# A change to a kernel

A Trainium2 kernel in Tile. Each change is traced through the code before it is run; then its result is given, and at the end why.

## The inputs

From the reference program:

~~~python
D_MODEL = 1024
BATCH = 1
SEQ = 1024
DEPTH = 1
GRID_W = 64
N_HEADS = 8
HEAD_DIM = 64
ATTN_W = N_HEADS * HEAD_DIM
NA_WIN_H = 8
NA_WIN_W = 16
SSM_W = 512
SSM_GROUP = 16
SSM_GROUPS = SSM_W // SSM_GROUP
SSM_STATE = 64
N_DIR = 2
DT_MIN = 1e-3
DT_MAX = 1e-1
LAMBDA_RE_MAX = -1e-4
N_BRANCH = 2
IN_COLS = 3 * ATTN_W + SSM_W + N_BRANCH * D_MODEL
D_FF = 2816
PLE_DIM = 256
RMS_EPS = 1e-6
kernel_name = "hybrid_natten_s5_macaron_block"
~~~

The reference program's inputs, by name, type and shape:

~~~text
x: float32 [1, 1024, 1024]
p: float32 [1, 1, 1024, 256]
ffn1_norm: float32 [1, 1024]
ffn1_w_gate: float32 [1, 1024, 2816]
ffn1_w_up: float32 [1, 1024, 2816]
ffn1_w_down: float32 [1, 2816, 1024]
mix_norm: float32 [1, 1024]
w_in: float32 [1, 1024, 4096]
na_rpb: float32 [1, 8, 15, 31]
ssm_lam_re: float32 [1, 2, 32, 64]
ssm_lam_im: float32 [1, 2, 32, 64]
ssm_log_dt: float32 [1, 2, 32]
ssm_b_re: float32 [1, 2, 32, 64, 16]
ssm_b_im: float32 [1, 2, 32, 64, 16]
ssm_c_re: float32 [1, 2, 32, 16, 64]
ssm_c_im: float32 [1, 2, 32, 16, 64]
ssm_d: float32 [1, 512]
ssm_glu_w: float32 [1, 512, 512]
ssm_glu_b: float32 [1, 512]
w_attn_out: float32 [1, 512, 1024]
w_ssm_out: float32 [1, 512, 1024]
w_out: float32 [1, 1024, 1024]
ffn2_norm: float32 [1, 1024]
ffn2_w_gate: float32 [1, 1024, 2816]
ffn2_w_up: float32 [1, 1024, 2816]
ffn2_w_down: float32 [1, 2816, 1024]
ple_norm: float32 [1, 1024]
ple_w_gate: float32 [1, 1024, 1024]
ple_w_proj: float32 [1, 256, 1024]
final_norm: float32 [1024]
~~~

## The kernel

This version passes the check below.

~~~python
import math
from contextlib import ExitStack, nullcontext
import concourse.bass as bass
import concourse.tile as tile
from concourse import mybir
from concourse._compat import with_exitstack
F32 = mybir.dt.float32
F32R = mybir.dt.float32r
I32 = mybir.dt.int32
AF = mybir.ActivationFunctionType
ALU = mybir.AluOpType
PSUM = bass.MemoryType.PSUM
DRAM = bass.MemoryType.DRAM
P = 128
SEQ = 1024
HT = 512
NF = 22
NK = 8
NH = 8
GRID = 64
L = 8
NCH = SEQ // L
NPAIR = 16
NPD = 32
XP = 2 * (NCH + 1)
XR = NPAIR * XP
KC0 = (0, 8, 24, 40)
KNC = (24, 32, 32, 24)
KVAR = (0, 1, 1, 2)
KF0 = (8, 0, 0, 0)
NEG = -1.0e30
PRI = 300
@with_exitstack
def encoder_block(ctx, tc, I, out):
    nc = tc.nc
    V, A, G, T = nc.vector, nc.scalar, nc.gpsimd, nc.tensor
    sb = ctx.enter_context(tc.tile_pool(name="sb", bufs=1))
    ps = ctx.enter_context(tc.tile_pool(name="ps", bufs=8, space=PSUM))
    dr = ctx.enter_context(tc.tile_pool(name="dr", bufs=1, space=DRAM))
    def const(name, shape, dt=F32):
        return sb.tile(shape, dt, name=name)
    def tl(tag, bufs, shape, dt=F32, name=None):
        return sb.tile(shape, dt, tag=tag, bufs=bufs, name=name or tag)
    BUFS = dict(x=32, st=3, w=12, hid=12, tmp=4)
    def tx(name):
        return tl("x", BUFS["x"], [P, HT], F32R, name)
    def tst(name="st"):
        return tl("st", BUFS["st"], [P, 1024], F32, name)
    def tw(name, shape=(P, 1024), dt=F32R):
        return tl("w", BUFS["w"], list(shape), dt, name)
    def thid(name, shape=(P, HT), dt=F32R):
        return tl("hid", BUFS["hid"], list(shape), dt, name)
    def tmp(name, shape=(P, HT), dt=F32):
        return tl("tmp", BUFS["tmp"], list(shape), dt, name)
    late = {"pool": None}
    def tmq(name, shape=(P, HT)):
        if late["pool"] is None:
            return tmp(name, shape)
        return late["pool"].tile(list(shape), F32, tag="tmq", bufs=8, name=name)
    def bank(name):
        return ps.tile([P, HT], F32, tag="ps", name=name)
    def dtile(name, shape):
        return dr.tile(list(shape), F32, name=name)
    gains = const("gains", [P, 5, NK])
    nc.sync.dma_start(gains, I["gains"])
    ones = const("ones", [P, P])
    V.memset(ones, 1.0 / SEQ)
    eps = const("eps", [P, 1])
    V.memset(eps, 1.0e-6)
    ident = const("ident", [P, P])
    glub = const("glub", [P, 4])
    h_d = dtile("h_d", [P, NK * SEQ])
    u_d = dtile("u_d", [NPD, P, NCH])
    v_d = dtile("v_d", [SEQ, 512])
    o_d = dtile("o_d", [512, SEQ])
    g_d = dtile("g_d", [16, P, SEQ])
    y_d = dtile("y_d", [NPD, P, NCH])
    y2_d = dtile("y2_d", [512, SEQ])
    f_d = dtile("f_d", [NPAIR, P, 512])
    e_d = dtile("e_d", [NPD, P, 384])
    side = {"gen": None, "wait": 0}
    def start(gen):
        side["gen"], side["wait"] = gen, next(gen, None)
        if side["wait"] is None:
            side["gen"] = None
    def tick():
        if side["gen"] is None:
            return
        side["wait"] -= 1
        if side["wait"] <= 0:
            gen, side["gen"] = side["gen"], None
            w = next(gen, None)
            if w is not None:
                side["gen"], side["wait"] = gen, w
    def drain():
        gen, side["gen"] = side["gen"], None
        if gen is not None:
            for _ in gen:
                pass
    def split(hi, lo, src, eng=V):
        A.copy(hi, src)
        return eng.tensor_tensor(lo, src, hi.bitcast(F32), ALU.subtract)
    def loadw(src, eng=V):
        st = tst("wst")
        nc.sync.dma_start(st, src)
        hi, lo = tw("wh"), tw("wl")
        split(hi, lo, st, eng)
        return hi, lo
    def mm3(o, w, wsl, x, first, last):
        (wh, wl), (xh, xl) = w, x
        T.matmul(o, lhsT=wh[:, wsl], rhs=xh, start=first, stop=False)
        T.matmul(o, lhsT=wh[:, wsl], rhs=xl, start=False, stop=False)
        T.matmul(o, lhsT=wl[:, wsl], rhs=xh, start=False, stop=last)
    def ksl(k):
        return slice(k * P, (k + 1) * P)
    def hsl(t):
        return slice(t * HT, (t + 1) * HT)
    whole = {}
    def new_h():
        hb = tl("h", 1, [P, 2 * XR], F32, "hbuf")
        whole["h"] = hb[:, 0:2 * NK * HT].rearrange("p (j t c) -> p j t c", t=2, c=HT)
        return [[hb[:, (2 * j + t) * HT:(2 * j + t + 1) * HT] for t in range(2)] for j in range(NK)]
    mark = {}
    def behind():
        return tc.issue_after(mark["ins"]) if "ins" in mark else nullcontext()
    class Norm:
        def __init__(self, h, t):
            self.h, self.t, self.acc, self.rest, self.n = h, t, None, None, HT
        def add(self, j, eng=G, last=False):
            if last:
                self.rest = tmq("sq", [P, self.n])
                A.activation(self.rest, self.h[j][self.t], AF.Square)
            elif self.acc is None:
                self.acc = thid("acc", [P, self.n], F32)
                A.activation(self.acc, self.h[j][self.t], AF.Square)
            else:
                sq = tmq("sq", [P, self.n])
                A.activation(sq, self.h[j][self.t], AF.Square)
                eng.tensor_tensor(self.acc, self.acc, sq, ALU.add)
        def stat(self, r=None):
            m = bank("ms")[:, 0:self.n]
            T.matmul(m, lhsT=ones, rhs=self.acc, start=True, stop=self.rest is None)
            if self.rest is not None:
                T.matmul(m, lhsT=ones, rhs=self.rest, start=False, stop=True)
            q = tmq("rq", [P, self.n])
            r = thid("rs", [P, self.n], F32) if r is None else r
            A.activation(r, m, AF.Abs_reciprocal_sqrt, bias=eps)
            V.tensor_tensor(q, r, r, ALU.mult)
            V.scalar_tensor_tensor(q, m, eps, q, ALU.add, ALU.mult)
            V.tensor_scalar(q, q, -0.5, 1.5, ALU.mult, ALU.add)
            V.tensor_tensor(r, r, q, ALU.mult)
            self.r = r
        def apply(self, gi, res, every, pool=()):
            for j in range(NK):
                xn = tmq("xn")
                with behind():
                    V.scalar_tensor_tensor(xn, self.h[j][self.t], gains[:, gi, j:j + 1], self.r, ALU.mult, ALU.mult)
                hi, lo = tx("xh"), tx("xl")
                split(hi, lo, xn, G if j in pool else V)
                res.append((hi, lo))
                yield every
    def down(h, t, ws, hid, scale, post=None, leads=(1,) * NK):
        n = len(ws)
        m0 = 0
        for lead in leads:
            os_ = [bank("dn") for _ in range(lead)]
            for i in range(n):
                for m, o in enumerate(os_, m0):
                    mm3(o, ws[i], ksl(m), hid[i, t], i == 0, i == n - 1)
                    tick()
            with tc.high_priority(offset=PRI):
                for m, o in enumerate(os_, m0):
                    V.scalar_tensor_tensor(h[m][t], o, scale, h[m][t], ALU.mult, ALU.add)
            if post is not None:
                for m in range(m0, m0 + lead):
                    post(m)
            m0 += lead
    def down_norm(h, scale, gi, store=None):
        xn = [[], []]
        na, nb = Norm(h, 0), Norm(h, 1)
        def post_a(m):
            na.add(m)
            if store is not None:
                store(m, 0)
        def post_b(m):
            nb.add(m, V if m % 2 else G)
            if store is not None:
                store(m, 1)
        def first():
            yield 11
            na.stat()
            yield 2
            yield from na.apply(gi, xn[0], 2, range(8))
        def second(wait):
            yield wait
            nb.stat()
            yield 1
            yield from nb.apply(gi, xn[1], 1, (1, 3, 5, 7))
        def half(t, ws, hid):
            if t == 0:
                down(h, 0, ws, hid, scale, post_a, (6, 2))
                start(first())
            else:
                down(h, 1, ws, hid, scale, post_b, (6, 2))
                drain()
        return xn, half, second
    def after(n, fn):
        def gen():
            yield n
            fn()
        return gen()
    def chain(*gens):
        for g in gens:
            yield from g
    def ffn(h, xn, wg, wu, wd, first_side, rest_side, last, W0=None, r=None):
        pend = None
        for f0 in range(0, NF, 2):
            hid, W, ws = {}, [], []
            for i in range(2):
                W.append(W0 if f0 + i == 0 and W0 is not None else (loadw(wg[f0 + i]), loadw(wu[f0 + i])))
            if f0 == 0:
                start(first_side)
            for i in range(2):
                ws.append(loadw(wd[f0 + i]))
            for t in range(2):
                for i in range(2):
                    a, b = bank("ga"), bank("up")
                    ab = ((a, W[i][0]), (b, W[i][1]))
                    order = [(o, w, k) for o, w in ab for k in range(NK)]
                    if f0 + t + i == 0:
                        order.sort(key=lambda v: v[2])
                    for o, w, k in order:
                        mm3(o, w, ksl(k), xn[t][k], k == 0, k == NK - 1)
                        tick()
                    with tc.high_priority(offset=PRI):
                        s, pr = tmp("silu"), tmp("prod")
                        if r is None:
                            A.activation(s, a, AF.Silu)
                            V.tensor_tensor(pr, s, b, ALU.mult)
                        else:
                            V.tensor_tensor(s, a, r[t], ALU.mult)
                            V.tensor_tensor(pr, b, r[t], ALU.mult)
                            A.activation(s, s, AF.Silu)
                            V.tensor_tensor(pr, s, pr, ALU.mult)
                        hid[i, t] = (thid("ph"), thid("pl"))
                        mark["ins"] = split(*hid[i, t], pr).ins
                    if pend is not None:
                        down(h, 0, *pend, 0.5)
                        down(h, 1, *pend, 0.5)
                        pend = None
                if f0 == NF - 2:
                    if t == 0:
                        drain()
                    last(t, ws, hid)
            pend = (ws, hid)
            if f0 == 0:
                drain()
                if rest_side is not None:
                    start(rest_side)
    gen = {}
    vecs = []
    def c32(name):
        if not vecs:
            big = thid("pvec", [P, 16, NPD], F32)
            vecs.extend(big[:, i] for i in range(16))
        return vecs.pop()
    def gconst(name, shape):
        return gp.tile(list(shape), F32, name="g_" + name)
    def exp_parts(x, nm):
        k, r, q = c32(nm + "k"), c32(nm + "r"), c32(nm + "q")
        ki = c32(nm + "i").bitcast(I32)
        V.tensor_scalar(x, x, -87.3, 88.0, ALU.max, ALU.min)
        V.tensor_scalar(k, x, 1.4426950408889634, None, ALU.mult)
        V.tensor_scalar(k, k, 12582912.0, None, ALU.add)
        V.tensor_scalar(k, k, -12582912.0, None, ALU.add)
        V.scalar_tensor_tensor(r, k, -0.693359375, x, ALU.mult, ALU.add)
        V.scalar_tensor_tensor(r, k, 2.12194440054690583e-4, r, ALU.mult, ALU.add)
        V.tensor_scalar(q, r, 1.0 / 40320.0, None, ALU.mult)
        for n in range(7, 0, -1):
            V.scalar_tensor_tensor(q, q, 1.0 / math.factorial(n), r, ALU.add, ALU.mult)
        V.tensor_scalar(k, k, 127.0, None, ALU.add)
        V.tensor_copy(ki, k)
        V.tensor_scalar(ki, ki, 23, None, ALU.logical_shift_left)
        return ki.bitcast(F32), q
    def gen_params():
        prm = gconst("prm", [P, 3, NPD])
        nc.sync.dma_start(prm, I["ssm_p"])
        nc.sync.dma_start(ident, I["ident"])
        nc.sync.dma_start(glub, I["glub"])
        lr, li, ld = prm[:, 0], prm[:, 1], prm[:, 2]
        s, q = exp_parts(ld, "d")
        dt = c32("dt")
        V.tensor_tensor(dt, s, q, ALU.mult)
        V.tensor_tensor(dt, dt, s, ALU.add)
        V.tensor_scalar(lr, lr, -1.0e-4, None, ALU.min)
        xr, y = c32("xr"), c32("y")
        V.tensor_tensor(xr, lr, dt, ALU.mult)
        V.tensor_tensor(y, li, dt, ALU.mult)
        s, q = exp_parts(xr, "e")
        e, em1 = c32("e"), c32("em1")
        V.tensor_tensor(q, s, q, ALU.mult)
        V.tensor_tensor(e, q, s, ALU.add)
        V.tensor_scalar(em1, s, -1.0, None, ALU.add)
        V.tensor_tensor(em1, em1, q, ALU.add)
        k = c32("kk")
        V.tensor_scalar(k, y, 1.0 / (2.0 * math.pi), None, ALU.mult)
        V.tensor_scalar(k, k, 12582912.0, None, ALU.add)
        V.tensor_scalar(k, k, -12582912.0, None, ALU.add)
        for c in (-6.28125, -0.0019350051879882812, -3.0199159819e-7):
            V.scalar_tensor_tensor(y, k, c, y, ALU.mult, ALU.add)
        V.tensor_scalar(y, y, -3.1415925, 3.1415925, ALU.max, ALU.min)
        hpi = gconst("hpi", [P, 1])
        V.memset(hpi, math.pi / 2.0)
        s2, c2 = c32("s2"), c32("c2")
        A.activation(s2, y, AF.Sin, scale=0.5)
        A.activation(c2, y, AF.Sin, scale=0.5, bias=hpi)
        cm1, cs, sn = c32("cm1"), c32("cs"), c32("sn")
        V.scalar_tensor_tensor(cm1, s2, -2.0, s2, ALU.mult, ALU.mult)
        V.scalar_tensor_tensor(sn, s2, 2.0, c2, ALU.mult, ALU.mult)
        V.tensor_scalar(cs, cm1, 1.0, None, ALU.add)
        pw = tst("pw")[:, 0:(L + 1) * 2 * NPD].rearrange("p (n r g) -> p n r g", r=2, g=NPD)
        V.memset(pw[:, 0, 0], 1.0)
        V.memset(pw[:, 0, 1], 0.0)
        V.tensor_tensor(pw[:, 1, 0], e, cs, ALU.mult)
        V.tensor_tensor(pw[:, 1, 1], e, sn, ALU.mult)
        nr, den = c32("nr"), c32("den")
        V.tensor_tensor(nr, em1, cs, ALU.mult)
        V.tensor_tensor(nr, nr, cm1, ALU.add)
        ni = pw[:, 1, 1]
        t0, t1 = c32("t0"), c32("t1")
        V.tensor_tensor(den, lr, lr, ALU.mult)
        V.tensor_tensor(t0, li, li, ALU.mult)
        V.tensor_tensor(den, den, t0, ALU.add)
        V.reciprocal(den, den)
        fr, fi = gconst("fr", [P, NPD]), gconst("fi", [P, NPD])
        V.tensor_tensor(fr, nr, lr, ALU.mult)
        V.tensor_tensor(t0, ni, li, ALU.mult)
        V.tensor_tensor(fr, fr, t0, ALU.add)
        V.tensor_tensor(fr, fr, den, ALU.mult)
        V.tensor_tensor(fi, ni, lr, ALU.mult)
        V.tensor_tensor(t1, nr, li, ALU.mult)
        V.tensor_tensor(fi, fi, t1, ALU.subtract)
        V.tensor_tensor(fi, fi, den, ALU.mult)
        tq = thid("tq", [P, 4, NPD], F32)
        n = 1
        while n < L:
            a0, a1 = pw[:, 1:n + 1, 0], pw[:, 1:n + 1, 1]
            b0 = pw[:, n:n + 1, 0].broadcast_to([P, n, NPD])
            b1 = pw[:, n:n + 1, 1].broadcast_to([P, n, NPD])
            d0, d1 = pw[:, n + 1:2 * n + 1, 0], pw[:, n + 1:2 * n + 1, 1]
            tt = tq[:, 0:n]
            V.tensor_tensor(d0, a0, b0, ALU.mult)
            V.tensor_tensor(tt, a1, b1, ALU.mult)
            V.tensor_tensor(d0, d0, tt, ALU.subtract)
            V.tensor_tensor(d1, a0, b1, ALU.mult)
            V.tensor_tensor(tt, a1, b0, ALU.mult)
            V.tensor_tensor(d1, d1, tt, ALU.add)
            n *= 2
        pg = gconst("pg", [P, 2, NPD, L])
        pe = gconst("pe", [P, 2, NPD, L + 1])
        for ri in range(2):
            for d in range(2):
                src = pw[:, :, ri, d::2].rearrange("p n g -> p g n")
                for n in range(L + 1):
                    r = n if d == 0 else L - n
                    G.tensor_copy(pe[:, ri, d::2, r:r + 1], src[:, :, n:n + 1])
                    if n < L:
                        s_ = L - 1 - n if d == 0 else n
                        G.tensor_copy(pg[:, ri, d::2, s_:s_ + 1], src[:, :, n:n + 1])
        rho = const("rho", [P, 2, NPD])
        V.tensor_copy(rho[:, 0], pw[:, L, 0])
        V.tensor_copy(rho[:, 1], pw[:, L, 1])
        rhoi = const("rhoi", [P, 2, NPD])
        V.tensor_copy(rhoi[:, 0], pw[:, L, 1])
        V.tensor_scalar(rhoi[:, 1], pw[:, L, 1], -1.0, None, ALU.mult)
        gen.update(fr=fr, fi=fi, pg=pg, pe=pe, rho=rho, rhoi=rhoi)
        dk = gconst("dk", [32, NPAIR])
        dm = gconst("dm", [32, 16])
        nc.sync.dma_start(dk, I["ssm_d"])
        nc.sync.dma_start(dm, I["dmask"])
        gen.update(dk=dk, dm=dm)
    def gen_pair(pr):
        pd = slice(2 * pr, 2 * pr + 2)
        bc = gp.tile([P, 4, 2, 16], F32, tag="bc", bufs=1, name="bc")
        nc.sync.dma_start(bc, I["ssm_bc"][pr])
        bb = gp.tile([P, 2, 2, 16], F32, tag="bb", bufs=1, name="bb")
        t16 = gp.tile([P, 2, 16], F32, tag="t16", bufs=1, name="t16")
        fr = gen["fr"][:, pd].unsqueeze(2).broadcast_to([P, 2, 16])
        fi = gen["fi"][:, pd].unsqueeze(2).broadcast_to([P, 2, 16])
        def cmul(o0, o1, a0, a1, b0, b1, t, neg=False):
            G.tensor_tensor(o0, a0, b0, ALU.mult)
            G.tensor_tensor(t, a1, b1, ALU.mult)
            G.tensor_tensor(o0, o0, t, ALU.subtract)
            G.tensor_tensor(o1, a0, b1, ALU.mult)
            G.tensor_tensor(t, a1, b0, ALU.mult)
            if neg:
                G.tensor_tensor(o1, o1, t, ALU.add)
                G.tensor_scalar(o1, o1, -1.0, None, ALU.mult)
            else:
                G.tensor_tensor(o1, o1, t, ALU.add)
        cmul(bb[:, 0], bb[:, 1], fr, fi, bc[:, 0], bc[:, 1], t16)
        gm = gp.tile([P, 2, 2, L, 16], F32, tag="gm", bufs=1, name="gm")
        tg = gp.tile([P, 2, L + 1, 16], F32, tag="tg", bufs=1, name="tg")
        def pb(k, ri, n):
            return gen[k][:, ri, pd].unsqueeze(3).broadcast_to([P, 2, n, 16])
        def ib(ap, n):
            return ap.unsqueeze(2).broadcast_to([P, 2, n, 16])
        cmul(gm[:, 0], gm[:, 1], pb("pg", 0, L), pb("pg", 1, L), ib(bb[:, 0], L), ib(bb[:, 1], L), tg[:, :, 0:L])
        em = gp.tile([P, 2, 2, L + 1, 16], F32, tag="em", bufs=1, name="em")
        cmul(em[:, 0], em[:, 1], pb("pe", 0, L + 1), pb("pe", 1, L + 1), ib(bc[:, 2], L + 1), ib(bc[:, 3], L + 1), tg, neg=True)
        for g in range(2):
            for r in range(2):
                for d in range(2):
                    n0 = 1 - d
                    nc.sync.dma_start(e_d[2 * pr + g, r * 64:(r + 1) * 64, (1 + d) * P:(2 + d) * P],
                                      em[g * 64:(g + 1) * 64, r, d, n0:n0 + L].rearrange("p n o -> p (n o)"))
        bd = gp.tile([P, 2, 2, 32], F32, tag="bd", bufs=1, name="bd")
        G.memset(bd, 0.0)
        G.tensor_copy(bd[0:64, :, :, 0:16], bb[0:64])
        G.tensor_copy(bd[64:128, :, :, 16:32], bb[64:128])
        return lambda: gen_pair_products(pr, gm, em, bd)
    def gen_pair_products(pr, gm, em, bd):
        tp = bank("tp")
        for d in range(2):
            for ri in range(2):
                T.transpose(tp[:, (2 * d + ri) * P:(2 * d + ri + 1) * P],
                            gm[:, ri, d].rearrange("p s i -> p (s i)"), ident)
        fm = tst("fm")[:, 0:512]
        for d in range(2):
            A.copy(fm[:, d * 256:(d + 1) * 256].rearrange("p (g r q) -> p g r q", g=2, r=2),
                   tp[:, d * 256:(d + 1) * 256].rearrange("p (r g q) -> p g r q", g=2, r=2))
        nc.scalar.dma_start(f_d[pr], fm)
        kp = bank("kp")
        for d, (o, lag) in enumerate(((128, 0), (0, 1))):
            for ri in range(2):
                T.matmul(kp[0:32, o:o + P], lhsT=bd[:, ri, d],
                         rhs=em[:, ri, d, lag:lag + L].rearrange("p n o -> p (n o)"),
                         start=(ri == 0), stop=(ri == 1))
        ka = gp.tile([32, 240], F32, tag="ka", bufs=1, name="ka")
        V.tensor_copy(ka[:, 0:128], kp[0:32, 0:128])
        V.tensor_copy(ka[:, 128:240], kp[0:32, 144:256])
        V.tensor_tensor(ka[:, 112:128], ka[:, 112:128], kp[0:32, 128:144], ALU.add)
        V.scalar_tensor_tensor(ka[:, 112:128], gen["dm"], gen["dk"][:, pr:pr + 1], ka[:, 112:128], ALU.mult, ALU.add)
        for s in range(L):
            nc.sync.dma_start(e_d[2 * pr:2 * pr + 2, s * 16:(s + 1) * 16, 0:P],
                              ka[:, (L - 1 - s) * 16:(L - 1 - s) * 16 + P])
    gp_cm = tc.tile_pool(name="gp", bufs=1)
    gp = gp_cm.__enter__()
    h = new_h()
    rr = [gp.tile([P, HT], F32, name=f"rr{t}") for t in range(2)]
    n0 = [Norm(h, 0), Norm(h, 1)]
    xg = [[], []]
    def scaled(t, j):
        hi, lo = tx("xh"), tx("xl")
        A.activation(hi, h[j][t], AF.Copy, scale=gains[:, 0, j:j + 1])
        V.scalar_tensor_tensor(lo, h[j][t], gains[:, 0, j:j + 1], hi.bitcast(F32), ALU.mult, ALU.subtract)
        xg[t].append((hi, lo))
        n0[t].add(j)
    W0 = [loadw(I["wg1"][0])]
    for j in range(NK):
        nc.sync.dma_start(h[j][0], I["xT"][ksl(j), hsl(0)])
        scaled(0, j)
        if j == 0:
            W0.append(loadw(I["wu1"][0]))
    for j in range(NK):
        nc.sync.dma_start(h[j][1], I["xT"][ksl(j), hsl(1)])
    def early():
        yield 14
        n0[0].stat(rr[0])
        for j in range(NK):
            scaled(1, j)
        yield 26
        n0[1].stat(rr[1])
    def gen_all():
        gen_params()
        yield 30
        for pr in range(NPAIR):
            fin = gen_pair(pr)
            yield 30
            fin()
            yield 26
    def store_h(m, t):
        nc.scalar.dma_start(h_d[:, (2 * m + t) * HT:(2 * m + t + 1) * HT], h[m][t])
    u, last, u_second = down_norm(h, 0.5, 1, store_h)
    ffn(h, xg, I["wg1"], I["wu1"], I["wd1"], early(), gen_all(), last, W0, rr)
    gp_cm.__exit__(None, None, None)
    win = I["win"]
    ap_cm = tc.tile_pool(name="ap", bufs=1)
    ap_ = ap_cm.__enter__()
    def proj(w, t, name):
        o = bank(name)
        for k in range(NK):
            mm3(o, w, ksl(k), u[t][k], k == 0, k == NK - 1)
            tick()
        return o
    X = tl("h", 1, [P, 2 * XR], F32, "X")
    Xt = X[:, 0:1]
    xten, xoff, xps = Xt.tensor, Xt.offset, Xt.ap[0]
    def xap(off, dims):
        return bass.AP(tensor=xten, offset=xoff + off, ap=[list(xps)] + [list(d) for d in dims])
    Xv = X.rearrange("p (r g n) -> p r g n", r=2, g=NPAIR)
    def load_u(pr):
        ut = thid("ut", [P, 2, NCH], F32)
        nc.sync.dma_start(ut, u_d[2 * pr:2 * pr + 2].rearrange("g p c -> p g c"))
        return ut
    def inject_load(pr):
        fm = thid("fmi", [P, HT], F32)
        nc.sync.dma_start(fm, f_d[pr])
        return load_u(pr), fm
    def inject(pr, ut, fm):
        o = bank("inj")
        for g in range(2):
            for d in range(2):
                T.matmul(o[:, (2 * g + d) * NCH:(2 * g + d + 1) * NCH], lhsT=fm[:, (2 * d + g) * P:(2 * d + g + 1) * P],
                         rhs=ut[:, g], start=True, stop=True)
        for g in range(2):
            for r in range(2):
                dst = Xv[g * 64:(g + 1) * 64, r, pr, 1:1 + 2 * NCH]
                src = o[r * 64:(r + 1) * 64, g * 256:(g + 1) * 256]
                if g == r:
                    A.copy(dst, src)
                else:
                    V.tensor_copy(dst, src)
    def coef(k):
        return gen[k].rearrange("p r (g d) -> p r g d", d=2)
    rr0 = coef("rho")[:, 0:1].broadcast_to([P, 2, NPAIR, 2])
    rri = coef("rhoi")
    sc1 = const("sc1", [P, 2, NPAIR, 2])
    sc2 = const("sc2", [P, 2, NPAIR, 2])
    scan = {"c": 0}
    def scan_steps(n):
        for c in range(scan["c"], min(scan["c"] + n, NCH)):
            def at(off, r=None):
                dims = [[XP, NPAIR], [257 - 2 * off, 2]]
                if r is None:
                    return xap(off, [[XR, 2]] + dims)
                return xap(off + r * XR, dims)
            V.tensor_tensor(sc1, at(c), rr0, ALU.mult)
            V.tensor_tensor(sc2, at(c), rri, ALU.mult)
            V.tensor_tensor(sc1, sc1, at(c + 1), ALU.add)
            V.tensor_tensor(at(c + 1, 0), sc1[:, 0], sc2[:, 1], ALU.add)
            V.tensor_tensor(at(c + 1, 1), sc1[:, 1], sc2[:, 0], ALU.add)
            scan["c"] = c + 1
    def ssm_out(pr):
        ms = []
        for g in range(2):
            em = thid("emi", [P, 4, NCH], F32)
            nc.sync.dma_start(em[:, 0:3].rearrange("p a b -> p (a b)"), e_d[2 * pr + g])
            nc.sync.dma_start(em[:, 3], u_d[2 * pr + g])
            ms.append(em)
        xs = tw("xs", [P, 2, 2, NCH], F32)
        for g in range(2):
            for r in range(2):
                for d in range(2):
                    sd = Xv[g * 64:(g + 1) * 64, r, pr, d * (NCH + 2):d * (NCH + 2) + NCH]
                    (A.copy if g == r else V.tensor_copy)(xs[r * 64:(r + 1) * 64, g, d], sd)
        def go():
            o = bank("yo")
            for g in range(2):
                oo = o[:, g * NCH:(g + 1) * NCH]
                T.matmul(oo, lhsT=ms[g][:, 0], rhs=ms[g][:, 3], start=True, stop=False)
                for d in range(2):
                    T.matmul(oo, lhsT=ms[g][:, 1 + d], rhs=xs[:, g, d], start=False, stop=(d == 1))
            ys = tmp("ys", [P, 2, NCH])
            A.copy(ys, o[:, 0:2 * NCH].rearrange("p (g c) -> p g c", g=2))
            nc.scalar.dma_start(y_d[2 * pr:2 * pr + 2].rearrange("g p c -> p g c"), ys)
        return go
    rowm = const("rowm", [P, 2, 12])
    colm = const("colm", [P, 3, 32])
    nc.sync.dma_start(rowm, I["rowm"])
    nc.sync.dma_start(colm, I["colm"])
    vdr = v_d.rearrange("(r c) d -> r c d", c=GRID)
    qkv = {}
    vld, tabs = {}, {}
    def qk_proj(hp, wq, wk):
        qs, kh, kl = [], [], []
        for t in range(2):
            o = proj(wq, t, "q")
            for i in range(2):
                if t == 0:
                    qs.append(tw("qs"))
                src = o[i * 64:(i + 1) * 64].rearrange("p (r b c) -> p r b c", r=8, b=4)
                hs, ls = slice(i * 64, (i + 1) * 64), slice((1 - i) * 64, (2 - i) * 64)
                def view(sl):
                    return qs[i][sl, hsl(t)].rearrange("p (b r c) -> p r b c", b=4, r=8)
                A.copy(view(hs), src)
                V.tensor_tensor(view(ls), src, view(hs).bitcast(F32), ALU.subtract)
        for t in range(2):
            o = proj(wk, t, "k")
            for i in range(2):
                if t == 0:
                    kh.append(tw("kh"))
                    kl.append(tw("kl"))
                hs, ls = slice(i * 64, (i + 1) * 64), slice((1 - i) * 64, (2 - i) * 64)
                A.activation(kh[i][hs, hsl(t)], o[hs], AF.Copy, scale=0.125)
                A.activation(kh[i][ls, hsl(t)], o[hs], AF.Copy, scale=0.125)
                for s_ in (hs, ls):
                    V.scalar_tensor_tensor(kl[i][s_, hsl(t)], o[hs], 0.125, kh[i][hs, hsl(t)].bitcast(F32),
                                           ALU.mult, ALU.subtract)
        for i in range(2):
            qkv[2 * hp + i] = (qs[i], kh[i], kl[i])
    def load_v(hd, cb):
        n = 4 * KNC[cb]
        vf = tmp("vf", [P, 4, 64])
        for g in range(4):
            nc.sync.dma_start(vf[0:n, g],
                              vdr[4 * g:4 * g + 4, KC0[cb]:KC0[cb] + KNC[cb], hd * 64:(hd + 1) * 64])
        hl = thid("vhl", [P, 2, 4, 64])
        A.copy(hl[0:n, 0], vf[0:n])
        V.tensor_tensor(hl[0:n, 1], vf[0:n], hl[0:n, 0].bitcast(F32), ALU.subtract)
        vld[hd, cb] = hl
    def make_tabs(hd, rb):
        bt = ap_.tile([P, 12, 32], F32, tag="bt", bufs=1, name="bt")
        e0 = 4 - 4 * rb
        nc.sync.dma_start(bt.rearrange("p r c -> p (r c)"), I["rpbw"][hd, :, e0 * 32:(e0 + 12) * 32])
        row = tmp("row", [P, 12, 32])
        G.tensor_tensor(row, bt,
                        rowm[:, rb].unsqueeze(2).broadcast_to([P, 12, 32]), ALU.add)
        res = []
        for v in range(3):
            n, f0 = (24, 32, 24)[v], (8, 0, 0)[v]
            tb = ap_.tile([P, 12, 32], F32, tag="tb", bufs=3, name="tb")
            G.tensor_tensor(tb[:, :, 0:n], row[:, :, f0:f0 + n],
                            colm[:, v, f0:f0 + n].unsqueeze(1).broadcast_to([P, 12, n]), ALU.add)
            res.append(tb)
        tabs[hd, rb] = res
    def attn_scores(hd, rb, cb):
        q, kh, kl = qkv[hd]
        n = KNC[cb]
        nk = 12 * n
        qv = q[:, rb * HT + cb * P:rb * HT + (cb + 1) * P]
        def kv(kt):
            return kt.rearrange("p (r c) -> p r c", c=GRID)[:, 4 * rb:4 * rb + 12, KC0[cb]:KC0[cb] + n]
        s3 = bank("s")[:, 0:nk].rearrange("p (r c) -> p r c", c=n)
        T.matmul(s3, lhsT=qv, rhs=kv(kh), start=True, stop=False)
        T.matmul(s3, lhsT=qv, rhs=kv(kl), start=False, stop=True)
        sm = ap_.tile([P, 384], F32, tag="sm", bufs=3, name="sm")[:, 0:nk]
        st = ap_.tile([P, 4], F32, tag="stat", bufs=4, name="stat")
        V.tensor_tensor_reduce(out=sm.rearrange("p (r c) -> p r c", c=n), in0=s3,
                               in1=tabs[hd, rb][KVAR[cb]][:, :, 0:n], scale=-1.0, scalar=3.0e38,
                               op0=ALU.add, op1=ALU.min, accum_out=st[:, 0:1])
        A.activation(sm, sm, AF.Exp, bias=st[:, 0:1], scale=-1.0, accum_out=st[:, 1:2])
        V.reciprocal(st[:, 2:3], st[:, 1:2])
        G.tensor_scalar(sm, sm, st[:, 2:3], None, ALU.mult)
        return sm
    def attn_turn(cb, sm):
        kp = 4 * KNC[cb]
        tp = bank("pt")
        for g in range(3):
            T.transpose(tp[0:kp, ksl(g)], sm[:, g * kp:(g + 1) * kp], ident)
        ph = ap_.tile([P, 384], F32R, tag="ph", bufs=2, name="pth")
        pl = ap_.tile([P, 384], F32R, tag="pl", bufs=2, name="ptl")
        A.copy(ph[0:kp], tp[0:kp, 0:384])
        V.tensor_tensor(pl[0:kp], tp[0:kp, 0:384], ph[0:kp].bitcast(F32), ALU.subtract)
        return ph, pl
    def attn_values(hd, rb, cb, O, ph, pl):
        kp = 4 * KNC[cb]
        hl = vld[hd, cb]
        oo = O[0:64, ksl(cb)]
        for g in range(3):
            vh, vl = hl[0:kp, 0, rb + g], hl[0:kp, 1, rb + g]
            T.matmul(oo, lhsT=vh, rhs=ph[0:kp, ksl(g)], start=(g == 0), stop=False)
            T.matmul(oo, lhsT=vh, rhs=pl[0:kp, ksl(g)], start=False, stop=False)
            T.matmul(oo, lhsT=vl, rhs=ph[0:kp, ksl(g)], start=False, stop=(g == 2))
        if cb == 3:
            ot = tmp("ot")
            A.copy(ot[0:64].rearrange("p (r b c) -> p b r c", r=8, b=4),
                   O[0:64].rearrange("p (b r c) -> p b r c", b=4, r=8))
            nc.scalar.dma_start(o_d[hd * 64:(hd + 1) * 64, hsl(rb)], ot[0:64])
    ydr = y_d.rearrange("g (t o) c -> g o t c", o=16)
    glu = {}
    def glu_load(m):
        yt = tst("yt")
        yv = yt.rearrange("p (t c) -> p t c", t=L)
        for g in range(8):
            nc.sync.dma_start(yv[g * 16:(g + 1) * 16], ydr[8 * m + g])
        yg = tw("yg", dt=F32)
        A.activation(yg, yt, AF.Gelu_apprx_tanh)
        glu[m] = yg
    def glu_split(t):
        glu["x"] = []
        for m in range(4):
            hi, lo = thid("yh"), thid("yl")
            split(hi, lo, glu[m][:, hsl(t)])
            glu["x"].append((hi, lo))
    def glu_w(m):
        st = tmp("wgs")
        nc.sync.dma_start(st, I["wglu"][m])
        hi, lo = thid("wgh"), thid("wgl")
        split(hi, lo, st)
        glu.setdefault("w", []).append((hi, lo))
    def glu_out(m, t):
        o = bank("glu")
        wm = glu["w"].pop(0)
        if 4 * t + m < 6:
            glu_w((m + 2) % 4)
        for k in range(4):
            mm3(o, wm, ksl(k), glu["x"][k], k == 0, k == 3)
        sg = tmp("sg")
        A.activation(sg, o, AF.Sigmoid, bias=glub[:, m:m + 1])
        V.tensor_tensor(sg, sg, glu[m][:, hsl(t)], ALU.mult)
        nc.scalar.dma_start(y2_d[ksl(m), hsl(t)], sg)
    stored = set()
    def mixer_side():
        yield from u_second(14)
        yield 8
        for r in range(2):
            V.memset(Xv[:, r, :, 0:1], 0.0)
            V.memset(Xv[:, r, :, XP - 1:XP], 0.0)
        ld = {}
        for pr in range(NPAIR):
            if pr in (0, 8):
                while pr // 4 not in stored:
                    yield 1
                yield 8
                ld[pr] = inject_load(pr)
                yield 8
            if pr % 8 < 7:
                ld[pr + 1] = inject_load(pr + 1)
            inject(pr, *ld.pop(pr))
            yield 3
        while 0 not in qkv:
            scan_steps(1)
            yield 1
        units = [(hd, rb, cb) for hd in range(NH) for rb in range(2) for cb in range(4)]
        n = len(units)
        for cb in range(4):
            load_v(0, cb)
        make_tabs(0, 0)
        scan_steps(4)
        yield 4
        sms, pts, O = {}, {}, {}
        so = {}
        SO = 49
        for j in range(n + 3):
            if j < n:
                hd, rb, cb = units[j]
                while hd not in qkv:
                    yield 1
                if cb == 0 and j > 0:
                    make_tabs(hd, rb)
                sms[j] = attn_scores(hd, rb, cb)
            if 0 <= j - 2 < n:
                pts[j - 2] = attn_turn(units[j - 2][2], sms.pop(j - 2))
            if 0 <= j - 3 < n:
                hd, rb, cb = units[j - 3]
                if cb == 0:
                    O[hd, rb] = bank("O")
                attn_values(hd, rb, cb, O[hd, rb], *pts.pop(j - 3))
                if rb == 1 and hd + 1 < NH:
                    load_v(hd + 1, cb)
            scan_steps(2)
            if j >= SO:
                p = j - SO
                if p == 0:
                    scan_steps(NCH)
                if p < NPAIR:
                    so[p] = ssm_out(p)
                if 0 <= p - 2 < NPAIR:
                    so.pop(p - 2)()
            yield 4 if j < SO else 3
        yield 4
        for m in range(4):
            glu_load(m)
        glu_w(0)
        glu_w(1)
        yield 12
        for t in range(2):
            glu_split(t)
            yield 4
            for m in range(4):
                glu_out(m, t)
                yield 4
    start(mixer_side())
    def gate_tile(w, m, t):
        o = proj(w, t, "gt")
        gs = tmp("gs")
        A.copy(gs, o)
        nc.sync.dma_start(g_d[m, :, hsl(t)], gs)
    for m0 in range(0, 4, 2):
        W = [loadw(win[12 + m0]), loadw(win[13 + m0])]
        Wx = [loadw(win[16]), loadw(win[17])] if m0 == 0 else []
        su = [tst("su"), tst("su")]
        for t in range(2):
            for i in range(2):
                o = proj(W[i], t, "sin")
                A.copy(su[i].rearrange("p (s c) -> p c s", s=L)[:, t * 64:(t + 1) * 64, :],
                       o.rearrange("p (c s) -> p c s", s=L))
            for i, w in enumerate(Wx):
                gate_tile(w, i, t)
        for i in range(2):
            for g in range(8):
                nc.sync.dma_start(u_d[8 * (m0 + i) + g].rearrange("(s i) c -> i s c", s=L),
                                  su[i][g * 16:(g + 1) * 16].rearrange("i (s c) -> i s c", s=L))
            stored.add(m0 + i)
    Wv = [loadw(I["wv"][i]) for i in range(4)]
    for tt in range(NK):
        o = bank("v")
        t, c0 = tt // 4, (tt % 4) * P
        for k in range(NK):
            wh, wl = (w[:, hsl(k % 2)] for w in Wv[k // 2])
            xh, xl = (x[:, c0:c0 + P] for x in u[t][k])
            T.matmul(o, lhsT=xh, rhs=wh, start=(k == 0), stop=False)
            T.matmul(o, lhsT=xh, rhs=wl, start=False, stop=False)
            T.matmul(o, lhsT=xl, rhs=wh, start=False, stop=(k == NK - 1))
            tick()
        vs = tmp("vs")
        A.copy(vs, o)
        nc.scalar.dma_start(v_d[tt * P:(tt + 1) * P, :], vs)
    def load_br(t):
        res = ([], [])
        for b in range(2):
            for k in range(4):
                st = tmp("br")
                hi, lo = tx("bh"), tx("bl")
                if b == 0:
                    nc.sync.dma_start(st, o_d[ksl(k), hsl(t)])
                    split(hi, lo, st)
                else:
                    nc.sync.dma_start(st.rearrange("p (s c) -> p s c", s=L),
                                      y2_d[ksl(k)].rearrange("p (s c) -> p s c", s=L)[:, :, t * 64:(t + 1) * 64])
                    sv = st.rearrange("p (s c) -> p c s", s=L)
                    hv, lv = (x.rearrange("p (c s) -> p c s", s=L) for x in (hi, lo))
                    split(hv, lv, sv)
                res[b].append((hi, lo))
        return res
    gm = 2
    for hp in range(4):
        wq, wk = loadw(win[hp]), loadw(win[4 + hp])
        w = loadw(win[16 + gm])
        qk_proj(hp, wq, wk)
        n = 2 if hp < 3 else 6
        for i in range(n):
            wn = loadw(win[17 + gm]) if i < n - 1 else None
            for t in range(2):
                gate_tile(w, gm, t)
            gm += 1
            w = wn
    W = [loadw(win[16 + m]) for m in (14, 15)]
    for i in range(2):
        gate_tile(W[i], 14 + i, 0)
    drain()
    oy = [load_br(0)]
    for i in range(2):
        gate_tile(W[i], 14 + i, 1)
    oy.append(load_br(1))
    ap_cm.__exit__(None, None, None)
    late["pool"] = ctx.enter_context(tc.tile_pool(name="lt", bufs=1))
    h = new_h()
    for t in range(2):
        for j in range(NK):
            nc.sync.dma_start(h[j][t], h_d[:, (2 * j + t) * HT:(2 * j + t + 1) * HT])
    xn, last, second = down_norm(h, 1.0, 2)
    pend = None
    for m0 in range(0, NK, 2):
        W = [loadw(I["was"][m0 + i]) for i in range(2)]
        ws = [loadw(I["wout"][m0 + i]) for i in range(2)]
        hid = {}
        for t in range(2):
            for i in range(2):
                m = m0 + i
                os_, gts = [], []
                for b in range(2):
                    gt = tmp("gt")
                    nc.sync.dma_start(gt, g_d[8 * b + m, :, hsl(t)])
                    A.activation(gt, gt, AF.Sigmoid)
                    o = bank("br")
                    for k in range(4):
                        mm3(o, W[i], ksl(4 * b + k), oy[t][b][k], k == 0, k == 3)
                        tick()
                    os_.append(o)
                    gts.append(gt)
                with tc.high_priority(offset=PRI):
                    for o, gt in zip(os_, gts):
                        V.tensor_tensor(gt, o, gt, ALU.mult)
                    V.tensor_tensor(gts[0], gts[0], gts[1], ALU.add)
                    hid[i, t] = (thid("mh"), thid("ml"))
                    mark["ins"] = split(*hid[i, t], gts[0]).ins
                if pend is not None:
                    down(h, 0, *pend, 1.0)
                    down(h, 1, *pend, 1.0)
                    pend = None
            if m0 == NK - 2:
                last(t, ws, hid)
        pend = (ws, hid)
    pn, last, p_second = down_norm(h, 0.5, 3)
    ffn(h, xn, I["wg2"], I["wu2"], I["wd2"], second(14), None, last)
    start(p_second(8))
    phl = {}
    for k in range(2):
        st = tst("pst")
        nc.sync.dma_start(st, I["pT"][ksl(k)])
        hi, lo = tw("pph"), tw("ppl")
        split(hi, lo, st)
        for t in range(2):
            phl[k, t] = (hi[:, hsl(t)], lo[:, hsl(t)])
    wpp = [loadw(I["wpp"][i]) for i in range(2)]
    QT = HT // 2
    parts = [(0, 0, HT), (1, 0, QT), (1, QT, HT)]
    class Fin(Norm):
        def __init__(self, part):
            t, c0, c1 = parts[part]
            self.h = [[hj[t][:, c0:c1]] for hj in h]
            self.t, self.acc, self.rest, self.n = 0, None, None, c1 - c0
            self.osl = slice(t * HT + c0, t * HT + c1)
    fin = [Fin(i) for i in range(3)]
    def embed(m, part, w):
        t, c0, c1 = parts[part] if part < 3 else (1, 0, HT)
        n = c1 - c0
        a, b = bank("pg")[:, 0:n], bank("pp")[:, 0:n]
        for k in range(2):
            mm3(b, wpp[m // 4], ksl((m % 4) * 2 + k), [x[:, c0:c1] for x in phl[k, t]], k == 0, k == 1)
            tick()
        for k in range(NK):
            mm3(a, w, ksl(k), [x[:, c0:c1] for x in pn[t][k]], k == 0, k == NK - 1)
            tick()
        s = tmp("ps", [P, n])
        hm = h[m][t][:, c0:c1]
        A.activation(s, a, AF.Sigmoid)
        V.tensor_tensor(s, s, b, ALU.mult)
        V.tensor_tensor(hm, hm, s, ALU.add)
        for i in ((1, 2) if part == 3 else (part,)):
            fin[i].add(m, V if m >= NK - 2 else G, m == NK - 1 and part == 2)
    def finish(part):
        f = fin[part]
        f.stat()
        for j in range(NK):
            if j < 3:
                G.tensor_tensor(f.h[j][0], f.h[j][0], f.r, ALU.mult)
            else:
                V.scalar_tensor_tensor(f.h[j][0], f.h[j][0], gains[:, 4, j:j + 1], f.r, ALU.mult, ALU.mult)
        t, c0, c1 = parts[part]
        for j0, j1 in ((3, 5), (0, 2), (5, 7), (2, 3), (7, 8)):
            nc.sync.dma_start(out.rearrange("(j p) c -> p j c", p=P)[:, j0:j1, f.osl], whole["h"][:, j0:j1, t, c0:c1])
    w0 = [loadw(I["wpg"][m]) for m in range(2)]
    for part in (0, 3):
        for m in range(2):
            embed(m, part, w0[m])
    drain()
    for m in range(2, NK - 2):
        w = loadw(I["wpg"][m])
        for part in (0, 3):
            embed(m, part, w)
    w0 = [loadw(I["wpg"][m]) for m in range(NK - 2, NK)]
    for part in range(3):
        for j in range(3):
            A.activation(fin[part].h[j][0], fin[part].h[j][0], AF.Copy, scale=gains[:, 4, j:j + 1])
        for m in range(2):
            embed(NK - 2 + m, part, w0[m])
        drain()
        if part < 2:
            start(after((16, 13)[part], lambda part=part: finish(part)))
    finish(2)
def _layout(x, p, ffn1_norm, ffn1_w_gate, ffn1_w_up, ffn1_w_down, mix_norm, w_in, na_rpb,
            ssm_lam_re, ssm_lam_im, ssm_log_dt, ssm_b_re, ssm_b_im, ssm_c_re, ssm_c_im,
            ssm_d, ssm_glu_w, ssm_glu_b, w_attn_out, w_ssm_out, w_out,
            ffn2_norm, ffn2_w_gate, ffn2_w_up, ffn2_w_down,
            ple_norm, ple_w_gate, ple_w_proj, final_norm):
    import numpy as np
    def a(v):
        return np.asarray(v)
    def tiles(w):
        k, n = w.shape
        return w.reshape(k // P, P, n // P, P).transpose(2, 1, 0, 3).reshape(n // P, P, k)
    def gain(g):
        return a(g).reshape(NK, P).T
    w_in = a(w_in)[0]
    d = {"xT": a(x)[0].T, "pT": a(p)[0, 0].T}
    d["gains"] = np.stack([gain(ffn1_norm), gain(mix_norm), gain(ffn2_norm), gain(ple_norm), gain(final_norm)], 1)
    for n, (wg, wu, wd) in (("1", (ffn1_w_gate, ffn1_w_up, ffn1_w_down)), ("2", (ffn2_w_gate, ffn2_w_up, ffn2_w_down))):
        d["wg" + n], d["wu" + n] = tiles(a(wg)[0]), tiles(a(wu)[0])
        d["wd" + n] = a(wd)[0].reshape(NF, P, 1024)
    d["win"] = tiles(w_in)
    d["wv"] = w_in[:, 1024:1536].reshape(4, 2, P, 512).transpose(0, 2, 1, 3).reshape(4, P, 1024)
    d["was"] = np.concatenate([tiles(a(w_attn_out)[0]), tiles(a(w_ssm_out)[0])], 2)
    d["wout"] = a(w_out)[0].reshape(NK, P, 1024)
    d["wglu"] = tiles(a(ssm_glu_w)[0])
    d["glub"] = a(ssm_glu_b)[0].reshape(4, P).T
    d["wpg"] = tiles(a(ple_w_gate)[0])
    d["wpp"] = tiles(a(ple_w_proj)[0]).reshape(2, 4, P, 256).transpose(0, 2, 1, 3).reshape(2, P, 1024)
    def par(v):
        v = np.broadcast_to(a(v), (2, 32, 64)).reshape(2, 16, 2, 64)
        return v.transpose(2, 3, 1, 0).reshape(P, NPD)
    d["ssm_p"] = np.stack([par(a(ssm_lam_re)[0]), par(a(ssm_lam_im)[0]), par(a(ssm_log_dt)[0][:, :, None])], 1)
    def bmat(v):
        return v.reshape(2, 16, 2, 64, 16).transpose(1, 2, 3, 0, 4).reshape(16, P, 2, 16)
    cm = [a(c)[0].transpose(0, 1, 3, 2) for c in (ssm_c_re, ssm_c_im)]
    d["ssm_bc"] = np.stack([bmat(a(ssm_b_re)[0]), bmat(a(ssm_b_im)[0]), bmat(cm[0]), bmat(cm[1])], 2)
    d["ssm_d"] = a(ssm_d)[0].reshape(16, 32).T
    d["dmask"] = np.tile(np.eye(16, dtype=np.float32), (2, 1))
    d["ident"] = np.eye(P, dtype=np.float32)
    pad = np.zeros((NH, 23, 47), np.float32)
    pad[:, 4:19, 8:39] = a(na_rpb)[0]
    rr, cc = np.arange(8), np.arange(16)
    e, f = np.arange(16), np.arange(32)
    er = e[None, :] - rr[:, None] + 7
    fc = f[None, :] - cc[:, None] + 15
    d["rpbw"] = pad[:, er[:, None, :, None], fc[None, :, None, :]].reshape(NH, P, 512)
    r = 8 * np.arange(2)[:, None, None] + rr[None, :, None]
    kr = 4 * np.arange(2)[:, None, None] + np.arange(12)[None, None, :]
    rs = np.clip(r - 4, 0, 8)
    rm = np.where((kr >= rs) & (kr < rs + 8), 0.0, NEG).astype(np.float32)
    d["rowm"] = np.broadcast_to(rm.transpose(1, 0, 2)[:, None], (8, 16, 2, 12)).reshape(P, 2, 12)
    cbv = np.array([0, 1, 3])
    c = 16 * cbv[:, None, None] + cc[None, :, None]
    kc = (np.array([0, 8, 40]) - np.array([8, 0, 0]))[:, None, None] + f[None, None, :]
    cs = np.clip(c - 8, 0, 48)
    cmk = np.where((kc >= cs) & (kc < cs + 16), 0.0, NEG).astype(np.float32)
    d["colm"] = np.broadcast_to(cmk.transpose(1, 0, 2)[None], (8, 16, 3, 32)).reshape(P, 3, 32)
    return {k: np.ascontiguousarray(v) for k, v in d.items()}
def build(nc, shapes):
    ins = {k: nc.dram_tensor("in_" + k, s, F32, kind="ExternalInput").ap() for k, s in shapes.items()}
    out = nc.dram_tensor("outT", (1024, SEQ), F32, kind="ExternalOutput").ap()
    with tile.TileContext(nc, schedule_with_timeline_sim=True) as tc:
        with tc.manual_schedule(engines={mybir.EngineType.PE}):
            encoder_block(tc, ins, out)
def kernel(**inputs):
    import numpy as np
    import concourse.bacc as bacc
    from concourse.bass_utils import run_bass_kernel_spmd
    arrays = _layout(**inputs)
    nc = bacc.Bacc("TRN2", target_bir_lowering=False, num_devices=1)
    build(nc, {k: v.shape for k, v in arrays.items()})
    r = run_bass_kernel_spmd(nc, [{"in_" + k: v for k, v in arrays.items()}], core_ids=[0])
    return np.ascontiguousarray(r.results[0]["outT"].T)[None]
~~~

## The check

Each version is built for the chip and then run in the instruction-level simulator with its race detector on. The run must end, and the outputs must be finite and agree with the reference within bounds. A version can fail by a data race, a semaphore race, a deadlock, NaN or inf, wrong values, a read of memory that it has not written, or a refusal by the build. The simulator fills memory that was never written with NaN and refuses most reads of bytes that still belong to an earlier tile. Tile gives a tile its slot at its first write; tiles of one tag take their slots in the order in which the code first writes them, while other ready work may be reordered; a deadlock over slots is found when the kernel is built.

## Change 1, to the kernel above

~~~diff
--- before.py
+++ after.py
@@ -731,8 +731,8 @@
         yield 4
         sms, pts, O = {}, {}, {}
         so = {}
-        SO = 49
-        for j in range(n + 3):
+        SO = 47
+        for j in range(n + 4):
             if j < n:
                 hd, rb, cb = units[j]
                 while hd not in qkv:
@@ -756,8 +756,8 @@
                     scan_steps(NCH)
                 if p < NPAIR:
                     so[p] = ssm_out(p)
-                if 0 <= p - 2 < NPAIR:
-                    so.pop(p - 2)()
+                if 0 <= p - 3 < NPAIR:
+                    so.pop(p - 3)()
             yield 4 if j < SO else 3
         yield 4
         for m in range(4):
~~~

### Trace

1. The hunks, in order.
   - Hunk 1: `SO` goes from 49 to 47, and the loop from 67 trips to 68 (n = 8·2·4 = 64). This moves the start of `ssm_out` (tag "hid": two `emi`; tag "w": one `xs`) and the tick spacing.
   - Hunk 2: each closure `go` runs three trips after its `ssm_out` instead of two. It touches banks "ps", tag "tmp" (`ys`) and `y_d`.

2. Does every pair still get its product? Now p = j − 47. `ssm_out(0)` is at j=47 and `ssm_out(15)` at j=62. `so.pop(p - 3)()` runs pair 0 at j=50, pair 7 at j=57 and pair 15 at j=65. The loop ends at j=67, so no key is missing and none is left. Trip 67 has `j - 3` = 64, which `< n` rejects, so it only yields. All of `y_d` is written before `glu_load`.

3. Is the scan finished at the earlier start? At p=0 `scan_steps(NCH)` is emitted before `ssm_out(0)`, whose `xs` copies read `Xv`. Every step up to c=127 is therefore traced first. Tile follows those accesses; no order is missing.

4. Where does j=47 fall among the main ticks? Counting from the end of `qk_proj(0)`, polling is caught at tick 1, `yield 4` puts j=0 at tick 5, and j=47 is at 5+188 = 193. The injections end near tick 145 of the 192 that precede this, so polling is indeed in force. Each head pair takes 32 gate ticks plus 32 projection ticks, so `qk_proj(3)` ends at tick 192. Thus heads 6 and 7 exist at j=48 (now tick 196), and `ssm_out(0)` is emitted after the six new q/k tiles.

5. Tag "hid", 12 slots. `load_v(hd + 1, cb)` follows the `attn_values` that last reads the old `vhl`, so four `vhl` are live. At j=50, before `ssm_out(3)`, pairs 0–2 hold six `emi`; the new pair makes eight. 4+8 = 12, exactly the number of slots, and then `go(0)` frees two. At j=51 and at j=55..58 (loads for head 7) the sum is again 12. Are there other hid tiles? `ut`, `fmi`, `acc` and `rs` are past their last reads, and the glu tiles come after the loop. The `emi` of p can wait for `go(p-4)` or for the `attn_values` that last reads an old `vhl`, both earlier on PE. No cycle here.

6. Tag "w", 12 slots, is tighter. At tick 193 there are six tiles of heads 6 and 7, `w` 2, `wn` 2, and head 5's three, whose last reader is the score matmul of this same j=47. `wn` may wait for that matmul, but `gate_tile` uses `w` meanwhile. After it: 10, `xs0` 11, `xs1` 12.
   `xs2` (tick 199) finds none free. Does PE need it before freeing one? `go(0)`, at tick 202, reads only `xs0` and `ms`, so it runs and frees `xs0` for `xs2`. `xs3` then gets the slot freed by `go(1)`. In general, with two slots, `xs(p)` waits for `go(p-2)`, emitted in trip p+1, while its own reader is in trip p+3. The order closes.

7. Could a weight load queued behind `xs` close a cycle? After tick 208 `w` is released and the next `loadw` asks for two slots behind `xs5`: 6+2+2 with `xs3..xs5` is 13. `go(3)` at tick 211 frees one and does not read the new weight, which is first read at tick 225. `xs6` then waits for `go(4)` at 214, and `xs7` for head 6's last score matmul at 217. At j=55 (tick 217) head 6 gives up three more slots. Head 7 is done at j=63. It costs stalls, not a cycle.

8. Banks and "tmp": one gate bank, scores, transpose, `O` and `yo` stay within 8. `ys` is written straight after `go` and leaves by DMA; its place in the order of "tmp" follows the order on PE. No longer lifetime arises there.

9. Tail: the old loop reached `glu_load` at 201+51+3+4 = 259; the new one at 193+60+3+4 = 260. The weight loads stand at 256 and 288, so `glu_load` crosses none. `glu_out(3, 0)` moves from 287 to 288, still inside the last gate tile, before `W` is loaded. Then `glu_out(2, 1)` is at 304 and the last is left to `drain()`, as before. The four `yg` fit once the q/k tiles are gone.

10. No operand, shape or PSUM accumulation flag changes; sums and order per product are the same. The riskiest accesses are the fourth live pair's `emi` writes, closed by 4+8 = 12 in `BUFS`, and the `xs2` wait, closed by `go(0)` needing only pair 0. The forecast is a pass.

Verdict before the run: it passes the check (chance of passing: 88 in 100).

### Result

The version passed the check.

## Why change 1 passed

A near version produced NaN or inf:

~~~text
NonfiniteError: y_d_78 has 16384 nan elements, 100%
~~~

From that version to this one:

~~~diff
--- before.py
+++ after.py
@@ -732,6 +732,6 @@
         sms, pts, O = {}, {}, {}
         so = {}
-        SO = 51
-        for j in range(n + 3):
+        SO = 47
+        for j in range(n + 4):
             if j < n:
                 hd, rb, cb = units[j]
@@ -757,6 +757,6 @@
                 if p < NPAIR:
                     so[p] = ssm_out(p)
-                if 0 <= p - 2 < NPAIR:
-                    so.pop(p - 2)()
+                if 0 <= p - 3 < NPAIR:
+                    so.pop(p - 3)()
             yield 4 if j < SO else 3
         yield 4
~~~

The place most easily broken is the tail of the delayed-call loop. `ssm_out(p)` stores its product only when its closure `go` is popped, by `nc.scalar.dma_start(y_d[2 * pr:2 * pr + 2]...`. Afterwards `glu_load` reads all 32 groups of `y_d`. So start plus delay plus 15 must not exceed the last trip.

Here 47 + 3 + 15 = 65, and `range(n + 4)` with n = 64 ends at j=67: all 16 closures run. In the kernel before the change, 49 + 2 + 15 = 66 is exactly the last trip of `range(n + 3)`.

The near version has 51 + 2 + 15 = 68 against a last trip of 66. At j=66 it makes `ssm_out(15)` but pops only pair 13. Closures 14 and 15 stay in `so`, so groups 28 to 31 are never stored, yet `glu_load(3)` reads them with g=4 to 7. One group is 128·128 = 16384 elements, which matches "16384 nan elements, 100%" in `y_d_78`. The rule comes from the code; the NaN comes from the simulator's fill of unwritten memory. With `SO = 47`, even 67 trips would cover the pops; the extra trip only yields (not run).

On a chip. No chip run of this version is shown, and a pass in the simulator leaves that open.

The trace in hindsight. Step 2 decided it: first pop at j=50, last at j=65, loop end at j=67, nothing left in `so`. The near version's NaN is the fault that step excludes. The recount also confirms 4+8 = 12 slots of "hid", `xs2` emitted at tick 199 before `go(0)` at 202, and `glu_load` at 260 against 259 before. The pass settles the doubts over "hid" and "w": the build found no slot deadlock. Step 8 asserted its bank total and the order in "tmp" without counting trips, so its reasoning was the thinnest.

To carry over. When a change moves the start or the delay of closures popped inside a counted loop, check that start + delay + last index stays within the last trip, because a closure left over drops its store silently. Then count the slots that the longer delay keeps live.
